# A change to a kernel

A Trainium2 kernel in raw Bass. Each change is traced through the code before it is run; then its result is given, and at the end why.

## The inputs

From the reference program:

~~~python
D_MODEL = 1024
BATCH = 1
SEQ = 512
DEPTH = 2
DEC_BATCH = 8
DEC_SEQ = 8
PAST_LEN = 2048
PAGE_SIZE = 128
N_A = DEPTH // 2
N_B = DEPTH - N_A
CONV_WIDTH = 31
D_FF = 4 * D_MODEL
PLE_DIM = 256
N_HEADS = 8
QK_NOPE = 128
QK_ROPE = 64
V_HEAD = 128
KV_LORA = 512
Q_LORA = 768
ROPE_THETA = 10000.0
Q_BLOCK = 128
EPS = 1e-6
SM_SCALE = (QK_NOPE + QK_ROPE) ** -0.5
kernel_name = 'yoco_conformer_mla_decoder_step'
_drawn_inputs = setup_inputs
def setup_inputs(seed: int = 0) -> dict:
    key = jax.random.key(seed)
    ks = iter(jax.random.split(key, 48))
    def nrm(shape, scale):
        return jax.random.normal(next(ks), shape, jnp.float32) * scale
    def gain(shape):
        return 1.0 + nrm(shape, 0.05)
    n_pages = PAST_LEN // PAGE_SIZE
    n_used = DEC_BATCH * n_pages
    n_phys = n_used + n_used // 4
    page_table = jax.random.permutation(next(ks), n_phys)[:n_used].reshape(DEC_BATCH, n_pages).astype(jnp.int32)
    return {
        'x_prompt': nrm((BATCH, SEQ, D_MODEL), 1.0),
        'x_sample': nrm((DEC_BATCH, DEC_SEQ, D_MODEL), 1.0),
        'state_conv': nrm((N_A, DEC_BATCH, CONV_WIDTH - 1, D_MODEL), 1.0),
        'cache_kv_latent': nrm((n_phys, PAGE_SIZE, KV_LORA), 1.0),
        'cache_k_rope': nrm((n_phys, PAGE_SIZE, QK_ROPE), 1.0),
        'page_table': page_table,
        'p_prompt': nrm((DEPTH, BATCH, SEQ, PLE_DIM), 1.0),
        'p_sample': nrm((DEPTH, DEC_BATCH, DEC_SEQ, PLE_DIM), 1.0),
        'norm_mix_pre': gain((DEPTH, D_MODEL)),
        'norm_mix_post': gain((DEPTH, D_MODEL)),
        'norm_ff_pre': gain((DEPTH, D_MODEL)),
        'norm_ff_post': gain((DEPTH, D_MODEL)),
        'conv_pw1': nrm((N_A, D_MODEL, 2 * D_MODEL), D_MODEL ** -0.5),
        'conv_dw': nrm((N_A, CONV_WIDTH, D_MODEL), CONV_WIDTH ** -0.5),
        'conv_dw_bias': nrm((N_A, D_MODEL), 0.01),
        'conv_ln_g': gain((N_A, D_MODEL)),
        'conv_ln_b': nrm((N_A, D_MODEL), 0.01),
        'conv_pw2': nrm((N_A, D_MODEL, D_MODEL), D_MODEL ** -0.5),
        'kv_in_norm': gain((D_MODEL,)),
        'w_dkv': nrm((D_MODEL, KV_LORA + QK_ROPE), D_MODEL ** -0.5),
        'kv_norm': gain((KV_LORA,)),
        'w_uk': nrm((KV_LORA, N_HEADS, QK_NOPE), KV_LORA ** -0.5),
        'w_uv': nrm((KV_LORA, N_HEADS, V_HEAD), KV_LORA ** -0.5),
        'w_dq': nrm((N_B, D_MODEL, Q_LORA), D_MODEL ** -0.5),
        'q_norm': gain((N_B, Q_LORA)),
        'w_uq': nrm((N_B, Q_LORA, N_HEADS * (QK_NOPE + QK_ROPE)), Q_LORA ** -0.5),
        'w_o': nrm((N_B, N_HEADS * V_HEAD, D_MODEL), (N_HEADS * V_HEAD) ** -0.5),
        'w_up': nrm((DEPTH, D_MODEL, D_FF), D_MODEL ** -0.5),
        'w_down': nrm((DEPTH, D_FF, D_MODEL), D_FF ** -0.5),
        'ple_proj': nrm((DEPTH, PLE_DIM, D_MODEL), PLE_DIM ** -0.5),
        'ple_gate': nrm((DEPTH, D_MODEL, D_MODEL), D_MODEL ** -0.5),
    }
def setup_inputs(seed=0):
    import zlib
    import numpy as np
    out = dict(_drawn_inputs(seed))
    spreads = {}
    factors = {'conv_dw_bias': 2.947, 'conv_ln_b': 6.042}
    for name, (base, spread) in spreads.items():
        noise = np.random.default_rng([zlib.crc32(name.encode()), seed]).standard_normal(out[name].shape)
        drawn = base * np.exp(spread * noise) if base else spread * noise
        out[name] = __import__('jax').numpy.asarray(drawn.astype(out[name].dtype))
    for name, factor in factors.items():
        out[name] = (out[name] * factor).astype(out[name].dtype)
    return out
~~~

## The kernel

This version passes the check below. Parts that the changes do not touch are left out, as marked.

~~~python
from contextlib import ExitStack
import numpy as np
import concourse.bass as bass
from concourse import mybir
F32 = mybir.dt.float32
F32R = mybir.dt.float32r
I32 = mybir.dt.int32
ACT = mybir.ActivationFunctionType
ALU = mybir.AluOpType
AX = mybir.AxisListType
P = 128
D = 1024
KT = D // P
TP, TS = 512, 64
T = TP + TS
H = T // 2
NS, TQ = 8, 8
CW = 31
FF = 4 * D
FC = 4
NCH = FF // P // FC
PLE = 256
NH, DN, DR, DV = 8, 128, 64, 128
CL, QL = 512, 768
PAGES, PAGE = 16, 128
EPS = 1e-6
SCALE = (DN + DR) ** -0.5
NEG = -1e30
RING, WRING = 4, 2
SLOT = 4 * (CL + DR)
WSLOT = 2048
VP = TP + CW - 1
VSQ = TQ + CW - 1
VW = VP + NS * VSQ
class Order:
    def __init__(self, keys):
        self.at = {k: n + 1 for n, k in enumerate(keys)}
    def __call__(self, *key):
        return self.at[key]
# ... lines 40 to 44 left out
PARTS, KIND = [], []
# ... lines 46 to 53 left out
LANDED = [16 * sum(PARTS[g % RING:g + 1:RING]) for g in range(len(PARTS))]
# ... lines 55 to 88 left out
BANKS = 4
# ... lines 90 to 98 left out
def decoder_step(nc, io):
    with ExitStack() as ctx:
        def sb(name, shape, dt=F32):
            return ctx.enter_context(nc.sbuf_tensor(name, shape, dt))
        def sem(name):
            return ctx.enter_context(nc.semaphore(name))
        bank = [ctx.enter_context(nc.psum_tensor(f"bank{i}", [P, 512], F32)) for i in range(8)]
        X = sb("X", [P, KT, T])
        AH, AL = sb("AH", [P, KT, T], F32R), sb("AL", [P, KT, T], F32R)
        BH, BL = sb("BH", [P, FC, T], F32R), sb("BL", [P, FC, T], F32R)
        Y = sb("Y", [P, KT, T])
        RAW = sb("RAW", [P, RING, SLOT])
        WH, WL = sb("WH", [P, WRING, WSLOT], F32R), sb("WL", [P, WRING, WSLOT], F32R)
        R1, R2 = sb("R1", [P, 2, H]), sb("R2", [P, 2, H])
        acc, sq = sb("acc", [P, 2, H]), sb("sq", [P, 2, H])
        scaled, prod = sb("scaled", [P, 2, H]), sb("prod", [P, 2, H])
        root = sb("root", [P, 2, H])
        ident, ones = sb("ident", [P, P]), sb("ones", [P, P])
# ... lines 117 to 120 left out
        S = sb("S", [P, 8064])
        V = S[:, 0:KT * VW].rearrange("p (m c) -> p m c", m=KT)
        v0 = KT * VW
        state_out = S[:, v0:v0 + 1024].rearrange("p (b c) -> p b c", b=2)
        x_stage = S[:, v0:v0 + D]
        taps_stage = RAW[:, 2, 0:D]
        state_stage = RAW[:, 3, 0:2 * D].rearrange("p (g n) -> p g n", g=2)
        yflat = Y[:, :, :].rearrange("p m t -> p (m t)")
        p_stage = S[:, 0:5 * PLE].rearrange("p (b c) -> p b c", b=5)
        QR = S[:, 0:2304].rearrange("p (j t) -> p j t", j=4)
# ... lines 131 to 141 stand in the diff
        vn = root[:, :, :].rearrange("p a b -> p (a b)")[:, 0:TP]
        ukT = acc[:, :, :].rearrange("p a b -> p (a b)")[:, 0:TP]
        PB = [prod[:, :, :].rearrange("p a b -> p (a b)")[:, 0:TP],
              scaled[:, :, :].rearrange("p a b -> p (a b)")[:, 0:TP]]
# ... lines 146 to 152 stand in the diff
        consts, ones_set, vecs, x_in, x_stage_in = sem("consts"), sem("ones_set"), sem("vecs"), sem("x_in"), sem("x_stage_in")
        turned, unturned = sem("turned"), sem("unturned")
        sq_done, acc_done, sum_done, root_done, rstd_done = (sem("sq_done"), sem("acc_done"), sem("sum_done"),
                                                             sem("root_done"), sem("rstd_done"))
        row_step = sem("row_step")
        a_hi, a_lo, x_done, sc_done = sem("a_hi"), sem("a_lo"), sem("x_done"), sem("sc_done")
        xg_done, y_out = sem("xg_done"), [sem("y_out0"), sem("y_out1")]
        out_sem = sem("out_sem")
# ... lines 161 to 166 left out
        conv_step, v_done, gate_sig = sem("conv_step"), sem("v_done"), sem("gate_sig")
# ... lines 168 to 172 left out
        relu_done, sq_relu, u_hi, u_lo = sem("relu_done"), sem("sq_relu"), sem("u_hi"), sem("u_lo")
# ... lines 174 to 180 left out
        def unit_end(phase, h):
            last = {"pw1": 2, "pw2": 2, "dkv": 1, "dq": 2, "uq": 2, "wo": 2, "gate0": 2, "gate1": 2,
# ... lines 183 to 186 left out
        read_before = {"sw": "pw1", "ff0": "pw2", "kv": "gate0", "mx": "dkv", "cq": "dq", "ff1": "wo"}
        gain_of = {"x0": "mix_pre0", "ff0": "ff_pre0", "g0": None, "kv": "kv_in", "mx": "mix_pre1",
                   "cq": "q_norm", "ff1": "ff_pre1", "g1": None, "sw": None}
        tokens = [(b * P, P) for b in range(4)] + [(TP, TS)]
        SLABS = {n: s for n, s, *_ in PHASES}
# ... lines 192 to 198 stand in the diff
                return x_done, XU(*key)
            if st == "sw":
                return sw_val, KT * h + m + 1
            return (ck_val, 4 * h + m + 1) if st == "ck" else (a_lo, A(*key))
        kvt_done, kvt_used = sem("kvt_done"), sem("kvt_used")
        v_mm, v_used, uk_mm, uk_used, ql_mm, ql_used = (sem("v_mm"), sem("v_used"), sem("uk_mm"), sem("uk_used"),
                                                        sem("ql_mm"), sem("ql_used"))
# ... lines 206 to 217 stand in the diff
        block = ctx.enter_context(nc.Block())
        def cache_loads(sp):
            g0 = RAW0["cache"]
            with sp.Fori(0, NS) as i:
                sp.dma_start(table[:], io["page_table"][bass.ds(i, 1), :]).then_inc(table_in, 16)
                sp.wait_ge(table_in, 16)
                sp.sem_clear(table_in)
                for j in range(RING):
                    pages = [sp.value_load(table[0:1, 4 * j + q:4 * j + q + 1], min_val=0,
                                           max_val=io["cache_kv_latent"].shape[0] - 1) for q in range(4)]
                    sp.wait_ge(pe_read_raw, 1 + j + RING * i)
                    sp.wait_ge(ones_set, 1)
# ... lines 230 to 240 stand in the diff
        def _(sp):
            def put(g, parts, dst_slot, i=None, per=0):
                for dst, src in parts:
                    sp.dma_start(dst, src).then_inc(landed[g % RING], 16)
            def slot(g, a, b):
                return RAW[:, g % RING, a:b]
            def cols(w, kt, c0, n):
                return w.rearrange("(k p) n -> p k n", p=P)[:, :, c0:c0 + n] if kt else None
            def free(g, i=0):
                kind, j = KIND[g - RING]
                if kind == "cache":
                    sp.wait_ge(pe_read_raw, 4 + j + 1)
# ... lines 253 to 263 left out
            def mlp(layer, phase):
                up = io["w_up"][layer].rearrange("(k p) (c n) -> p c k n", p=P, n=256)
                down = io["w_down"][layer].rearrange("(c k p) n -> p c k n", p=P, k=FC)
                g0, d0 = RAW0[phase], DENSE0[phase]
# ... lines 268 to 344 left out
            for j in range(6):
# ... lines 346 to 349 left out
                for n, h in enumerate(heads):
                    sp.dma_start(dst[:, :, n * (e1 - e0):(n + 1) * (e1 - e0)], uq[:, :, h, e0:e1])\
                        .then_inc(landed[g % RING], 16)
            for j in range(4):
                g = RAW0["kvh"] + j
                free(g)
                for n, w in enumerate((io["w_uk"], io["w_uv"])):
                    sp.dma_start(slot(g, 1024 * n, 1024 * n + 1024).rearrange("p (k n) -> p k n", k=4),
                                 w.rearrange("(k p) h n -> p k (h n)", p=P)[:, :, 256 * j:256 * j + 256])\
# ... lines 359 to 365 stand in the diff
                free(g)
                sp.dma_start(slot(g, 0, WSLOT).rearrange("p (k n) -> p k n", k=4),
                             io["w_uv"].rearrange("(k p) h n -> p k (h n)", p=P)[:, :, 512 * j:512 * j + 512])\
                    .then_inc(landed[g % RING], 16)
            dense("wo", io["w_o"][0], KT, 256)
            sp.wait_ge(a_lo, A("o", 1, NH - 1))
            load_p(1)
# ... lines 373 to 378 stand in the diff
            g, k, j = dense_slabs[d]
            return 1024 if (k, j) == ("dkv", 2) else floats.get(k, 2048)
        def landed_at(d):
            g = dense_slabs[d][0]
            return landed[g % RING], LANDED[g]
# ... lines 384 to 389 left out
        def _(act):
# ... lines 391 to 468 left out
            for h in range(2):
# ... lines 470 to 473 left out
                for m in range(KT):
# ... lines 475 to 478 left out
                    nc.scalar.activation(prod[:, n % 2, :], scaled[:, SC("sw", h, m) % 2, :], ACT.Sigmoid,
                                         bias=gain("ln_b", m), scale=gain("ln_g", m)).then_inc(sw_sig, 1)
# ... lines 481 to 495 left out
            def mlp(layer):
# ... lines 497 to 517 left out
                for e in range(4):
                    kt, part = e // 2, e % 2
# ... lines 520 to 592 left out
            for hd in range(NH):
# ... lines 594 to 599 left out
                def exp(qb):
# ... lines 601 to 605 left out
                    nc.scalar.activation(PB[n % 2][:, 0:w], bank[4 + n % 2][:, 0:w], ACT.Exp, scale=SCALE,
                                         bias=tiny[:, c + 1:c + 2], accum_out=tiny[:, c + 2:c + 3]).then_inc(s_exp, 1)
# ... lines 608 to 624 left out
                pt(2)
                pt(3)
                act.wait_ge(pv_mm, hd + 1)
# ... lines 628 to 643 stand in the diff
            for hd in range(NH):
                if hd % 4 == 0:
                    hi(DENSE0["uv"] + hd // 4 + 1)
                act.wait_ge(uv_mm, hd + 1)
                nc.scalar.activation(AH[:, hd, TP:T], bank[hd % 4][:, 0:TS], ACT.Copy).then_inc(a_hi, 1)
# ... lines 649 to 667 left out
        def _(pool):
# ... lines 669 to 673 left out
            def add(st, h, m, src, own=True):
# ... lines 675 to 684 left out
                else:
                    pool.wait_ge(acc_done, ACC(st, h, m - 1))
                    nc.gpsimd.tensor_tensor(acc[:, h, :], acc[:, h, :], src, ALU.add).then_inc(acc_done, 1)
            def scale(st, h, m, src):
# ... lines 689 to 693 left out
                    pool.wait_ge(s, v)
                nc.gpsimd.tensor_tensor(scaled[:, SC(st, h, m) % 2, :], src, R2[:, h, :], ALU.mult).then_inc(sc_done, 1)
# ... lines 696 to 703 stand in the diff
                for m in range(KT):
                    add("x0", h, m, None)
            pool.wait_ge(unturned_v, 13)
            pool.wait_ge(unturned_a, 13)
            with pool.Fori(0, 2) as i:
                for j in range(4):
# ... lines 710 to 712 left out
                    nc.gpsimd.tensor_tensor(vm[:, 0, CW - 1:CW - 1 + H], scaled[:, 0, :], prod[:, 0, :], ALU.mult)\
                        .then_inc(v_done, 1)
# ... lines 715 to 788 left out
            nc.gpsimd.tensor_copy(CS[:, :, :], CK[:, :, TP:T]).then_inc(cs_done, 1)
            lo_steps("uq")
            lo_steps("kvh")
            lo_steps("uv")
# ... lines 793 to 806 stand in the diff
            def link(ins):
                steps[0] += 1
                ins.then_inc(dve_step, 1)
                dve.wait_ge(dve_step, steps[0])
# ... lines 811 to 926 left out
            def mlp(layer):
# ... lines 928 to 944 left out
                for e in range(4):
                    kt, part = e // 2, e % 2
# ... lines 947 to 1007 left out
            def rotate(n, t):
                dve.wait_ge(rot_done, n + 1)
                for b, c0, c1 in ((6, 0, TP), (7, TP, T)):
                    nc.vector.tensor_tensor(flat["prod"][:, c0:c1], bank[b][:, 0:c1 - c0], SIN[:, c0:c1], ALU.mult)\
                        .then_inc(rope_step, 1)
                nc.vector.tensor_tensor(t, t, COS, ALU.mult).then_inc(rope_step, 1)
                dve.wait_ge(rope_step, 4 * n + 3)
                nc.vector.tensor_tensor(t, t, flat["prod"][:, 0:T], ALU.add).then_inc(rope_step, 1)
# ... lines 1016 to 1018 left out
            for n, (h, m) in enumerate(pairs + pairs[:8]):
                u = UNIT0["uq"] + n
                dve.wait_ge(unit_done, u + 1)
                dst = half(Y, m, h) if n < 16 else half(QR, m, h)
                nc.vector.tensor_copy(dst, bank[u % BANKS][:, 0:H]).then_inc(bank_free, 1)
# ... lines 1024 to 1032 stand in the diff
                dve.wait_ge(v_mm, hd + 1)
                if hd:
                    dve.wait_ge(pv_mm, hd)
# ... lines 1036 to 1039 left out
                nc.vector.tensor_copy(ukT, bank[2][:, 0:CL]).then_inc(uk_used, 1)
# ... lines 1041 to 1044 left out
                def top(qb):
# ... lines 1046 to 1055 left out
                def norm(qb):
# ... lines 1057 to 1061 left out
                    nc.vector.tensor_scalar(PB[n % 2][:, 0:w], PB[n % 2][:, 0:w], tiny[:, c + 3:c + 4], None,
                                            ALU.mult).then_inc(p_ready, 1)
# ... lines 1064 to 1068 left out
                top(3)
                norm(2)
                norm(3)
                dve.wait_ge(a_hi, A("o", 0, hd))
                nc.vector.tensor_tensor(AL[:, hd, 0:TP], bank[7][:, 0:TP], AH[:, hd, 0:TP].bitcast(F32), ALU.subtract)\
# ... lines 1074 to 1123 stand in the diff
            for hd in range(NH):
                dve.wait_ge(a_hi, A("o", 1, hd))
                nc.vector.tensor_tensor(AL[:, hd, TP:T], bank[hd % 4][:, 0:TS], AH[:, hd, TP:T].bitcast(F32),
                                        ALU.subtract).then_inc(a_lo, 1)
# ... lines 1128 to 1136 left out
        def _(pe):
            def three(out, wsl, hl, first, last, kslices):
                (wh, wl), (xh, xl) = wsl, hl
                nc.tensor.matmul(out, wh, xh, start=first, stop=False)
                nc.tensor.matmul(out, wh, xl, start=False, stop=False)
                return nc.tensor.matmul(out, wl, xh, start=False, stop=last)
# ... lines 1143 to 1198 left out
                    ins = nc.tensor.transpose(dst[:, 0:NG], flat["prod"][0:NG, 0:P], ident[0:NG, 0:NG])
# ... lines 1200 to 1236 left out
            for e, (m, g) in enumerate(STATES):
# ... lines 1238 to 1240 left out
                for q in range(4):
                    if m is None:
                        rows = V[:, 4 * g + q, TP:VP]
                    else:
                        a = VP + (4 * g + q) * VSQ + TQ
                        rows = V[:, m, a:a + CW - 1]
# ... lines 1247 to 1255 left out
            def mlp(layer):
# ... lines 1257 to 1284 left out
                for e in range(4):
                    kt, part = e // 2, e % 2
# ... lines 1287 to 1318 left out
            for j in range(6):
# ... lines 1320 to 1333 left out
                if j < 5:
# ... lines 1335 to 1339 left out
                    for c in range(4):
                        nc.tensor.transpose(bank[4][0:n, c * P:(c + 1) * P], CK[:, c, t0:t0 + n], ident[:, :])
                    nc.tensor.transpose(bank[5][0:n, 0:DR], KR[0:DR, t0:t0 + n], ident[0:DR, 0:DR])\
                        .then_inc(kv_turned, 1)
            pe.wait_ge(bank_free, freed(u - 1))
            for j in range(4):
# ... lines 1346 to 1354 stand in the diff
            for hd in range(NH):
                d = DENSE0["kvh"] + hd // 2
                slot = RAW[:, (RAW0["kvh"] + hd // 2) % RING]
# ... lines 1358 to 1392 left out
                def scores(qb):
                    n, w = 4 * hd + qb, (qb + 1) * P
                    if n >= 2:
                        pe.wait_ge(s_exp, n - 1)
                    r0 = DR * (hd % 2)
                    q = slice(qb * P, (qb + 1) * P)
                    dst = bank[4 + n % 2][:, 0:w]
                    nc.tensor.matmul(dst, Y[:, hd, q], kT[:, 0:w], start=True, stop=False)
                    nc.tensor.matmul(dst, QR[r0:r0 + DR, hd // 2, q], KR[r0:r0 + DR, 0:w], start=False, stop=True)\
                        .then_inc(s_mm, 1)
                def turn(qb):
                    n = 4 * hd + qb
                    pe.wait_ge(p_ready, n + 1)
                    if n:
                        pe.wait_ge(pt_used, n)
                    for k in range(qb + 1):
                        ins = nc.tensor.transpose(bank[6][:, k * P:(k + 1) * P], PB[n % 2][:, k * P:(k + 1) * P],
                                                  ident[:, :])
                    ins.then_inc(pt_mm, 1)
# ... lines 1412 to 1426 left out
                                           start=k == 0, stop=k == 3)
                ins.then_inc(pv_mm, 1)
# ... lines 1429 to 1490 stand in the diff
                if hd % 4 == 0:
                    slab_ready(d)
# ... lines 1493 to 1521 left out
_OUTS = [("y_prompt", (1, TP, D)), ("y_sample", (NS, TQ, D)), ("new_conv_prompt", (1, 1, CW - 1, D)),
         ("new_conv_sample", (1, NS, CW - 1, D)), ("new_kv_prompt", (1, TP, CL)), ("new_kr_prompt", (1, TP, DR)),
         ("new_kv_sample", (NS, TQ, CL)), ("new_kr_sample", (NS, TQ, DR))]
def shape_constants():
# ... lines 1526 to 1533 stand in the diff
    ang = (pos[None, :] * freqs.astype(np.float32)[:, None]).astype(np.float32)
    c[:, 320:320 + T] = np.tile(np.cos(ang), (P // hd, 1))
    c[:, 896:896 + T] = np.tile(np.sin(ang), (P // hd, 1))
# ... lines 1537 to 1541 left out
def kernel(**inputs):
# ... lines 1543 to 1545 left out
    arrays, io = {}, {}
    for name in _INS:
        a = np.ascontiguousarray(inputs[name])
        arrays[f"in_{name}"] = a
        io[name] = nc.dram_tensor(f"in_{name}", a.shape, mybir.dt.from_np(a.dtype), kind="ExternalInput").ap()
    arrays["in_consts"] = shape_constants()
    io["consts"] = nc.dram_tensor("in_consts", (P, 1600), F32, kind="ExternalInput").ap()
    for name, shape in _OUTS:
        io[name] = nc.dram_tensor(f"out_{name}", shape, F32, kind="ExternalOutput").ap()
# ... lines 1555 to 1557 left out
~~~

## The check

Each version is built for the chip and then run in the instruction-level simulator with its race detector on. The run must end, and the outputs must be finite and agree with the reference within bounds. A version can fail by a data race, a semaphore race, a deadlock, NaN or inf, wrong values, a read of memory that it has not written, or a refusal by the build. The simulator fills memory that was never written with NaN and refuses most reads of bytes that still belong to an earlier tile. The race detector takes semaphore waits and drains, with what follows from them, as order. Queue order serves between TensorE's matmuls and transposes, except in the row-tile case below; on another engine it does not order a compute instruction's write after an earlier compute instruction's read, whatever the distance. It also counts as data races, when nothing orders them, two engines on one PSUM bank and 32-partition quadrant, reads included; two matmuls from different row tiles of one tiling mode into one bank and quadrant; and two Pool instructions in which different Q7 cores both read or both write the same 16 partitions, the cores being counted from each operand's start partition. A wait on an engine's compute instruction covers its earlier compute instructions. Most reads of SBUF or PSUM bytes last written under another tensor's name are refused, padding included.

## Change 1, to the kernel above

~~~diff
--- before.py
+++ after.py
@@ -131,11 +131,11 @@
         KR = S[:, 2304:2880]
         QLAT = S[:, 2880:4928].rearrange("p (c q) -> p c q", c=4)
         CS = S[:, 4928:5184].rearrange("p (c t) -> p c t", c=4)
-        QRS = S[0:DR, 5184:5696]
+        QRS = S[:, 5184:5696]
         CK = S[:, 5696:8000].rearrange("p (c t) -> p c t", c=4)
         PT = S[:, 5696:7744].rearrange("p (k q) -> p k q", k=4)
-        KTS = S[:, 5696:6976].rearrange("p (b c) -> p b c", b=2)
-        PS = S[:, 6976:8064].rearrange("p (k q) -> p k q", k=17)
+        SPT = S[:, 5696:5952].rearrange("p (k q) -> p k q", k=4)
+        OUT, OUTN = S[0:64, 5952:6464], S[0:64, 6464:6976]
         COS, SIN, ROT = S[:, 2880:3456], S[:, 3456:4032], S[:, 4032:4160]
         kv_stage = S[:, 4160:4736]
         kT = sq[:, :, :].rearrange("p a b -> p (a b)")[:, 0:TP]
@@ -146,7 +146,7 @@
         flat = {n: t[:, :, :].rearrange("p a b -> p (a b)") for n, t in
                 (("prod", prod), ("scaled", scaled), ("sq", sq), ("root", root), ("acc", acc))}
         cmask = R2[:, :, :].rearrange("p a b -> p (a b)")[:, 0:P]
-        nmask = R2[:, :, :].rearrange("p a b -> p (a b)")[0:TQ, P:P + 64]
+        nmask = R2[:, :, :].rearrange("p a b -> p (a b)")[0:64, P:P + TQ]
         landed = [sem(f"landed{i}") for i in range(RING)]
         hi_done, lo_done, w_used, pe_read_raw = sem("hi_done"), sem("lo_done"), sem("w_used"), sem("pe_read_raw")
         unit_done, bank_free = sem("unit_done"), sem("bank_free")
@@ -192,7 +192,9 @@
         KR_STEP = 7
         STATES = [(m, g) for m in range(KT) for g in range(2)] + [(None, 0), (None, 1)]
         NORM_OF = {"sw": "lv"}
-        SM = 13
+        SM = Order([("mask",), ("new_top",)] + [(w, j) for j in range(4) for w in ("top", "bias", "sum", "out")]
+                   + [("recip",), ("scale",)])
+        NSM = len(SM.at)
         def scaled_read(key):
             st, h, m = key
             if st in ("y0", "m0", "y1", "m1"):
@@ -206,12 +208,13 @@
         s_mm, s_masked, s_max, s_exp, s_rec, p_ready = (sem("s_mm"), sem("s_masked"), sem("s_max"), sem("s_exp"),
                                                         sem("s_rec"), sem("p_ready"))
         pt_mm, pt_used, pv_mm = sem("pt_mm"), sem("pt_used"), sem("pv_mm")
-        table_in, page_mm, page_c, page_r, qk_mm, new_in, new_nat, new_nat_c = (
-            sem("table_in"), sem("page_mm"), sem("page_c"), sem("page_r"), sem("qk_mm"), sem("new_in"),
-            sem("new_nat"), sem("new_nat_c"))
-        sm_step, max_t, max_b, den_b, prob, out_mm, lat_out = (sem("sm_step"), sem("max_t"), sem("max_b"),
-                                                               sem("den_b"), sem("prob"), sem("out_mm"), sem("lat_out"))
-        new_mm, dve_step = sem("new_mm"), sem("dve_step")
+        table_in, page_mm, key_hi, key_lo, score_mm, new_in, q_hi, q_lo = (
+            sem("table_in"), sem("page_mm"), sem("key_hi"), sem("key_lo"), sem("score_mm"), sem("new_in"), sem("q_hi"),
+            sem("q_lo"))
+        new_mm, new_nat, new_nat_c, sm_step, exp_done, spt_mm, spt_c, out_mm, lat_out = (
+            sem("new_mm"), sem("new_nat"), sem("new_nat_c"), sem("sm_step"), sem("exp_done"), sem("spt_mm"),
+            sem("spt_c"), sem("out_mm"), sem("lat_out"))
+        dve_step, dup_set, seen, qsr_zero = sem("dve_step"), sem("dup_set"), sem("seen"), sem("qsr_zero")
         qrs_mm, qrs_c, uv_mm, y_turned, y_copied_v, y_copied_a = (sem("qrs_mm"), sem("qrs_c"), sem("uv_mm"),
                                                                   sem("y_turned"), sem("y_copied_v"), sem("y_copied_a"))
         table = sb("table", [1, PAGES], I32)
@@ -230,11 +233,12 @@
                     if j == 0:
                         sp.wait_ge(lo_done, DENSE0["kvh"] + 4)
                     for q in range(4):
-                        dst = RAW[:, (g0 + j) % RING, 576 * q:576 * q + 576].rearrange("p (a c) -> p a c", a=1)
-                        sp.dma_start(dst[:, :, 0:CL],
+                        dst = RAW[:, (g0 + j) % RING].rearrange("p (a c) -> p a c", a=1)
+                        sp.dma_start(dst[:, :, q * CL:(q + 1) * CL],
                                      io["cache_kv_latent"].rearrange("n p c -> p n c")[:, bass.ds(pages[q], 1)])\
                             .then_inc(landed[(g0 + j) % RING], 16)
-                        sp.dma_start(dst[:, :, CL:CL + DR],
+                        r = 4 * CL + DR * (q // 2 + 2 * (q % 2))
+                        sp.dma_start(dst[:, :, r:r + DR],
                                      io["cache_k_rope"].rearrange("n p c -> p n c")[:, bass.ds(pages[q], 1)])\
                             .then_inc(landed[(g0 + j) % RING], 16)
         @block.sync
@@ -359,7 +363,7 @@
                         .then_inc(landed[g % RING], 16)
             sp.wait_ge(sc_done, SC("cq", 1, 5))
             sp.dma_start(cmask, io["consts"][:, 128:256]).then_inc(consts, 16)
-            sp.dma_start(nmask, io["consts"][0:TQ, 256:320]).then_inc(consts, 16)
+            sp.dma_start(nmask, io["consts"][0:64, 256:264]).then_inc(consts, 16)
             cache_loads(sp)
             for j in range(2):
                 g = RAW0["uv"] + j
@@ -373,6 +377,18 @@
             mlp(1, "mlp1")
             ple(1, "ple1")
             dense("gate1", io["ple_gate"][1], KT, 256)
+        scratch = flat["acc"]
+        NK, NKR = scratch[:, 0:32].rearrange("p (c t) -> p c t", c=4), scratch[0:DR, 32:40]
+        SN, PN = scratch[0:64, 64:72], scratch[0:64, 72:80]
+        TOP, NM, ALPHA, PSUMS, SUMQ = (scratch[0:64, 80 + 8 * k:88 + 8 * k] for k in range(5))
+        QS = flat["prod"][:, 0:256].rearrange("p (c q) -> p c q", c=4)
+        QSR = flat["prod"][:, 256:384].rearrange("p (r q) -> p r q", r=2)
+        NEWC, NPT = flat["sq"][0:TQ, 0:CL], flat["root"][0:TQ, 0:64]
+        SP = flat["scaled"][0:64, 0:512]
+        rope_bank = bank[3][:, 0:256].rearrange("p (a b) -> p a b", a=4)
+        DUP = flat["sq"][:, 0:256].rearrange("p (e c) -> p e c", e=2)
+        def col(t, j):
+            return t[:, j:j + 1]
         dense_slabs = [(g, k, j) for g, (k, j) in enumerate(KIND) if k != "cache"]
         floats = {"ple0": 2048, "ple1": 2048, "uq": 1536}
         def slab_size(d):
@@ -628,16 +644,55 @@
                 if hd == 0:
                     act.wait_ge(unit_done, unit_end("uq", 1))
                 nc.scalar.activation(AH[:, hd, 0:TP], bank[7][:, 0:TP], ACT.Copy).then_inc(a_hi, 1)
-            with act.Fori(0, NS) as i:
-                for kt in range(16):
-                    act.wait_ge(page_mm, kt + 1 + 16 * i)
-                    act.wait_ge(qk_mm, kt + 1 + 16 * i)
-                    nc.scalar.activation(KTS[:, kt % 2, 0:CL], bank[4 + kt % 2][:, 0:CL], ACT.Copy).then_inc(page_c, 1)
-                act.wait_ge(new_nat, 1 + i)
-                nc.scalar.activation(flat["sq"][0:TQ, 0:CL], bank[3][0:TQ, 0:CL], ACT.Copy).then_inc(new_nat_c, 1)
-                act.wait_ge(sm_step, 11 + SM * i)
-                nc.scalar.activation(PS[:, 0:16, :], PS[:, 0:16, :], ACT.Exp, scale=SCALE).then_inc(prob, 1)
-                nc.scalar.activation(PS[0:TQ, 16, :], PS[0:TQ, 16, :], ACT.Exp, scale=SCALE).then_inc(prob, 1)
+            def key(c, n):
+                act.wait_ge(page_mm, c + 1 + 5 * n)
+                if c == 0:
+                    act.wait_ge(score_mm, n + 1)
+                dst, src = (BH[:, c, 0:TP], bank[4 + c][:, 0:TP]) if c < 4 else (BH[:, :, TP:T], rope_bank)
+                nc.scalar.activation(dst, src, ACT.Copy).then_inc(key_hi, 1)
+            def queries(i):
+                act.wait_ge(new_in, 5 + 5 * i)
+                act.wait_ge(score_mm, 1 + 4 * i)
+                nc.scalar.activation(AH[:, 0:4, TP:T], QS, ACT.Copy).then_inc(q_hi, 1)
+                nc.scalar.activation(AH[:, 4:6, TP:T], QSR, ACT.Copy).then_inc(q_hi, 1)
+            def new_values(i):
+                act.wait_ge(new_nat, 2 + i)
+                nc.scalar.activation(NEWC, bank[4][0:TQ, 0:CL], ACT.Copy).then_inc(new_nat_c, 1)
+            def slab(j, i, last):
+                act.wait_ge(sm_step, SM("bias", j) + NSM * i)
+                nc.scalar.activation(SP, bank[0][0:64, :], ACT.Exp, scale=SCALE, bias=col(NM, j), accum_out=col(PSUMS, j))\
+                    .then_inc(exp_done, 1)
+                if j == 0:
+                    nc.scalar.activation(PN, SN, ACT.Exp, scale=SCALE, bias=col(NM, 0), accum_out=col(PSUMS, 4))\
+                        .then_inc(exp_done, 1)
+                else:
+                    nc.scalar.activation(col(ALPHA, j), col(NM, j - 1), ACT.Exp, scale=-1.0, bias=col(NM, j))\
+                        .then_inc(exp_done, 1)
+                if not last:
+                    for c in range(3):
+                        key(c, j + 1 + 4 * i)
+                act.wait_ge(spt_mm, j + 1 + 4 * i)
+                act.wait_ge(pe_read_raw, 4 + j + 4 * i)
+                nc.scalar.activation(SPT, bank[1][:, 0:256].rearrange("p (k q) -> p k q", k=4), ACT.Copy)\
+                    .then_inc(spt_c, 1)
+                if j == 0:
+                    nc.scalar.activation(NPT, bank[1][0:TQ, 256:320], ACT.Copy).then_inc(spt_c, 1)
+                if not last:
+                    for c in range(3, 5):
+                        key(c, j + 1 + 4 * i)
+            def sequence(i, last):
+                for j in range(4):
+                    slab(j, i, last and j == 3)
+                if not last:
+                    queries(i + 1)
+                    new_values(i + 1)
+            queries(0)
+            for c in range(5):
+                key(c, 0)
+            new_values(0)
+            with act.Fori(0, NS - 1) as i:
+                sequence(i, False)
+            sequence(NS - 1, True)
             act.wait_ge(lat_out, 1 + NS)
             hi(DENSE0["uv"])
             nc.scalar.activation(BH[:, :, 0:TP], QLAT[:, :, :], ACT.Copy).then_inc(b_hi, 1)
@@ -696,8 +751,8 @@
             nc.gpsimd.memset(ones[:], 1.0).then_inc(ones_set, 1)
             nc.gpsimd.memset(eps[:], EPS).then_inc(ones_set, 1)
             nc.gpsimd.memset(V[:, :, 0:CW - 1], 0.0).then_inc(ones_set, 1)
-            for s, n in ((bank_free, BANKS), (w_used, WRING), (v_done, 3), (u_lo, 2), (qk_mm, 2), (page_c, 2),
-                         (page_r, 2), (lat_out, 1)):
+            for s, n in ((bank_free, BANKS), (w_used, WRING), (v_done, 3), (u_lo, 2), (key_lo, 5), (score_mm, 1), (new_nat, 1),
+                         (lat_out, 1)):
                 pool.sem_inc(s, n)
             lo(0)
             for h in range(2):
@@ -793,14 +848,6 @@
             lo_steps("wo")
             after_mixer("y1", "x3")
             mlp(1)
-        scratch = flat["acc"]
-        NK, NKR = scratch[:, 0:32].rearrange("p (c t) -> p c t", c=4), scratch[0:DR, 32:40]
-        MX0, MX1, MB = scratch[:, 64:128], scratch[:, 128:192], scratch[:, 192:256]
-        LS, LI, SN = scratch[:, 256:320], scratch[:, 320:384], scratch[0:TQ, 384:448]
-        MROW, DIAG = scratch[0:64, 448:449], scratch[0:64, 450:514]
-        QS = flat["prod"][:, 0:256].rearrange("p (c q) -> p c q", c=4)
-        QSR = flat["prod"][0:DR, 256:320]
-        NEWC = flat["sq"][0:TQ, 0:CL]
         @block.vector
         def _(dve):
             steps = [0]
@@ -1024,9 +1071,12 @@
             dve.wait_ge(bank_free, freed(UNIT0["uq"] + 23))
             for j in range(4):
                 rotate(1 + j, QR[:, j, :])
+            for e in range(2):
+                for r in range(2):
+                    nc.vector.tensor_copy(DUP[:, e, DR * r:DR * r + DR], ident[:, DR * e:DR * e + DR]).then_inc(dup_set, 1)
             dve.wait_ge(qrs_mm, 1)
             nc.vector.tensor_copy(QRS.rearrange("p (s h t) -> p h s t", s=NS, h=NH),
-                                  bank[5][0:DR, 0:512].rearrange("p (h s t) -> p h s t", s=NS, h=NH)).then_inc(qrs_c, 1)
+                                  bank[5][:, 0:512].rearrange("p (h s t) -> p h s t", s=NS, h=NH)).then_inc(qrs_c, 1)
             dve.wait_ge(consts, 48)
             dve.wait_ge(kv_out, 32 * 5)
             for hd in range(NH):
@@ -1074,50 +1124,80 @@
                     .then_inc(a_lo, 1)
             dve.wait_ge(cs_done, 1)
             dve.wait_ge(ql_used, NH)
-            with dve.Fori(0, NS) as i:
-                dve.wait_ge(lat_out, 1 + i)
+            def gather(i):
+                dve.wait_ge(new_nat, i + 1)
                 nc.vector.tensor_copy(NK, CS[:, :, bass.ds(TQ * i, TQ)]).then_inc(new_in, 1)
                 nc.vector.tensor_copy(NKR, KR[0:DR, bass.ds(TP + TQ * i, TQ)]).then_inc(new_in, 1)
                 nc.vector.tensor_copy(QS, QLAT[:, :, bass.ds(64 * i, 64)]).then_inc(new_in, 1)
-                nc.vector.tensor_copy(QSR, QRS[:, bass.ds(64 * i, 64)]).then_inc(new_in, 1)
-                for kt in range(16):
-                    dve.wait_ge(page_mm, kt + 1 + 16 * i)
-                    dve.wait_ge(qk_mm, kt + 1 + 16 * i)
-                    nc.vector.tensor_copy(KTS[0:DR, kt % 2, CL:CL + P], bank[6 + kt % 2][0:DR, 0:P]).then_inc(page_r, 1)
-                def step(n, ins):
-                    ins.then_inc(sm_step, 1)
+                for r in range(2):
+                    rows = slice(DR * r, DR * r + DR)
+                    nc.vector.tensor_copy(QSR[rows, r, :], QRS[rows, bass.ds(64 * i, 64)]).then_inc(new_in, 1)
+            def queries(i):
+                dve.wait_ge(q_hi, 2 + 2 * i)
+                nc.vector.tensor_tensor(AL[:, 0:4, TP:T], QS, AH[:, 0:4, TP:T].bitcast(F32), ALU.subtract)\
+                    .then_inc(q_lo, 1)
+                nc.vector.tensor_tensor(AL[:, 4:6, TP:T], QSR, AH[:, 4:6, TP:T].bitcast(F32), ALU.subtract)\
+                    .then_inc(q_lo, 1)
+            def key(c, n):
+                dve.wait_ge(key_hi, c + 1 + 5 * n)
+                dst, part, src = (BL[:, c, 0:TP], BH[:, c, 0:TP], bank[4 + c][:, 0:TP]) if c < 4 else \
+                    (BL[:, :, TP:T], BH[:, :, TP:T], rope_bank)
+                nc.vector.tensor_tensor(dst, src, part.bitcast(F32), ALU.subtract).then_inc(key_lo, 1)
+            def step(ins):
+                ins.then_inc(sm_step, 1)
+            def new_top(i):
                 dve.wait_ge(new_mm, 1 + i)
-                step(1, nc.vector.tensor_tensor(SN, bank[2][0:TQ, 0:64], nmask, ALU.add))
-                dve.wait_ge(qk_mm, 16 + 2 + 16 * i)
-                for b, mx in ((0, MX0), (1, MX1)):
-                    step(2 + b, nc.vector.tensor_reduce(mx, bank[b][:, 0:512].rearrange("p (k q) -> p q k", q=64), AX.X,
-                                                        ALU.max))
-                dve.wait_ge(sm_step, 3 + SM * i)
-                step(4, nc.vector.tensor_tensor(MX0, MX0, MX1, ALU.max))
-                dve.wait_ge(sm_step, 4 + SM * i)
-                step(5, nc.vector.tensor_tensor(MX0[0:TQ], MX0[0:TQ], SN, ALU.max))
-                dve.wait_ge(max_t, 1 + i)
-                step(6, nc.vector.tensor_reduce(MROW, bank[6][0:64, 0:P], AX.X, ALU.max))
-                dve.wait_ge(sm_step, 6 + SM * i)
-                step(7, nc.vector.tensor_scalar(DIAG, ident[0:64, 0:64], MROW, None, ALU.mult))
-                dve.wait_ge(max_b, 1 + i)
-                step(8, nc.vector.tensor_copy(MB, bank[7][:, 0:64]))
-                dve.wait_ge(sm_step, 8 + SM * i)
-                for b in range(2):
-                    step(9 + b, nc.vector.tensor_tensor(
-                        PS[:, 8 * b:8 * b + 8, :], bank[b][:, 0:512].rearrange("p (k q) -> p k q", q=64),
-                        MB.rearrange("p (a q) -> p a q", a=1).to_broadcast([P, 8, 64]), ALU.subtract))
-                step(11, nc.vector.tensor_tensor(PS[0:TQ, 16, :], SN, MB[0:TQ], ALU.subtract))
-                dve.wait_ge(prob, 2 + 2 * i)
-                step(12, nc.vector.tensor_reduce(LS, PS[:, 0:16, :].rearrange("p k q -> p q k"), AX.X, ALU.add))
-                dve.wait_ge(den_b, 1 + i)
-                step(13, nc.vector.reciprocal(LI, bank[6][:, 0:64]))
-                dve.wait_ge(sm_step, 13 + SM * i)
+                step(nc.vector.tensor_tensor(SN, bank[3][0:64, 256:264], nmask, ALU.add))
+                dve.wait_ge(sm_step, SM("mask") + NSM * i)
+                step(nc.vector.tensor_reduce(col(TOP, 4), SN, AX.X, ALU.max))
+            def slab(j, i, last):
+                if j == 3 and not last:
+                    gather(i + 1)
+                dve.wait_ge(score_mm, j + 2 + 4 * i)
+                step(nc.vector.tensor_reduce(col(TOP, j), bank[0][0:64, :], AX.X, ALU.max))
+                dve.wait_ge(sm_step, SM("top", j) + NSM * i)
+                if j == 0:
+                    step(nc.vector.tensor_scalar(col(NM, 0), col(TOP, 0), col(TOP, 4), -SCALE, ALU.max, ALU.mult))
+                else:
+                    step(nc.vector.tensor_scalar(col(NM, j), col(TOP, j), -SCALE, col(NM, j - 1), ALU.mult, ALU.min))
+                if not last:
+                    for c in range(5):
+                        key(c, j + 1 + 4 * i)
+                    if j == 3:
+                        queries(i + 1)
+                dve.wait_ge(exp_done, 2 * j + 2 + 8 * i)
+                if j == 0:
+                    step(nc.vector.tensor_tensor(col(SUMQ, 0), col(PSUMS, 0), col(PSUMS, 4), ALU.add))
+                    dve.wait_ge(pe_read_raw, 5 + j + 4 * i)
+                    step(nc.vector.tensor_copy(OUT, bank[2][0:64, :]))
+                else:
+                    step(nc.vector.tensor_scalar(col(SUMQ, j), col(SUMQ, j - 1), col(ALPHA, j), col(PSUMS, j),
+                                                 ALU.mult, ALU.add))
+                    dve.wait_ge(pe_read_raw, 5 + j + 4 * i)
+                    dve.wait_ge(sm_step, SM("sum", j) + NSM * i)
+                    step(nc.vector.scalar_tensor_tensor(out=OUT, in0=OUT, scalar=col(ALPHA, j), in1=bank[2][0:64, :],
+                                                        op0=ALU.mult, op1=ALU.add))
+            def sequence(i, last):
+                for j in range(4):
+                    slab(j, i, last and j == 3)
+                step(nc.vector.reciprocal(col(SUMQ, 4), col(SUMQ, 3)))
+                dve.wait_ge(sm_step, SM("recip") + NSM * i)
+                step(nc.vector.tensor_scalar(OUTN, OUT, col(SUMQ, 4), None, ALU.mult))
+                if not last:
+                    new_top(i + 1)
                 dve.wait_ge(out_mm, 1 + i)
-                nc.vector.tensor_tensor(QLAT[:, :, bass.ds(64 * i, 64)],
-                                        bank[3][:, 0:256].rearrange("p (c q) -> p c q", c=4),
-                                        LI.rearrange("p (a q) -> p a q", a=1).to_broadcast([P, 4, 64]), ALU.mult)\
-                    .then_inc(lat_out, 1)
+                nc.vector.tensor_copy(QLAT[:, :, bass.ds(64 * i, 64)],
+                                      bank[6][:, 0:256].rearrange("p (c q) -> p c q", c=4)).then_inc(lat_out, 1)
+            nc.vector.memset(QSR, 0.0).then_inc(qsr_zero, 1)
+            dve.wait_ge(qsr_zero, 1)
+            gather(0)
+            queries(0)
+            for c in range(5):
+                key(c, 0)
+            new_top(0)
+            with dve.Fori(0, NS - 1) as i:
+                sequence(i, False)
+            sequence(NS - 1, True)
             dve.wait_ge(b_hi, 9)
             nc.vector.tensor_tensor(BL[:, :, 0:TP], QLAT[:, :, :], BH[:, :, 0:TP].bitcast(F32), ALU.subtract)\
                 .then_inc(b_lo, 1)
@@ -1346,9 +1426,10 @@
                 rot(1 + j, QR[:, j, :])
             pe.wait_ge(rope_step, 20)
             pe.wait_ge(kv_staged, 10)
+            pe.wait_ge(dup_set, 4)
             for h in range(NH):
                 e = h % 2
-                ins = nc.tensor.matmul(bank[5][0:DR, h * TS:(h + 1) * TS], ident[:, e * DR:(e + 1) * DR],
+                ins = nc.tensor.matmul(bank[5][:, h * TS:(h + 1) * TS], DUP[:, e, :],
                                        QR[:, h // 2, TP:T], start=True, stop=True)
             ins.then_inc(qrs_mm, 1)
             pe.wait_ge(qrs_c, 1)
@@ -1429,62 +1510,95 @@
             pe.wait_ge(a_lo, A("o", 0, NH - 1))
             pe.wait_ge(ql_used, NH)
             g0 = RAW0["cache"]
-            with pe.Fori(0, NS) as i:
-                pe.wait_ge(lat_out, 1 + i)
-                def page(kt):
-                    j, q = kt // 4, kt % 4
-                    if q == 0:
-                        pe.wait_ge(landed[(g0 + j) % RING], LANDED[g0 + j] + 128 * i)
-                    pe.wait_ge(page_c, kt + 1 + 16 * i)
-                    pe.wait_ge(page_r, kt + 1 + 16 * i)
-                    src = RAW[:, (g0 + j) % RING, q * 576:(q + 1) * 576]
-                    for c in range(4):
-                        nc.tensor.transpose(bank[4 + kt % 2][:, c * P:(c + 1) * P], src[:, c * P:(c + 1) * P], ident[:, :])
-                    nc.tensor.transpose(bank[6 + kt % 2][0:DR, 0:P], src[:, CL:CL + DR], ident[:, :]).then_inc(page_mm, 1)
-                def score(kt):
-                    pe.wait_ge(page_c, kt + 3 + 16 * i)
-                    pe.wait_ge(page_r, kt + 3 + 16 * i)
-                    dst = bank[kt // 8][:, (kt % 8) * 64:(kt % 8 + 1) * 64]
-                    for c in range(4):
-                        nc.tensor.matmul(dst, KTS[:, kt % 2, c * P:(c + 1) * P], QS[:, c, :],
-                                         start=c == 0, stop=False)
-                    nc.tensor.matmul(dst, KTS[0:DR, kt % 2, CL:CL + P], QSR, start=False,
-                                     stop=True).then_inc(qk_mm, 1)
-                page(0)
-                pe.wait_ge(new_in, 4 + 4 * i)
-                for kt in range(16):
-                    if kt < 15:
-                        page(kt + 1)
-                    score(kt)
+            def page_slab(j, c):
+                src = RAW[:, (g0 + j) % RING]
+                if c < 4:
+                    for q in range(4):
+                        ins = nc.tensor.transpose(bank[4 + c][:, q * P:(q + 1) * P],
+                                                  src[:, q * CL + c * P:q * CL + (c + 1) * P], ident[:, :])
+                else:
+                    for q in range(2):
+                        a = 4 * CL + q * P
+                        ins = nc.tensor.transpose(bank[3][:, q * P:(q + 1) * P], src[:, a:a + P], ident[:, :])
+                ins.then_inc(page_mm, 1)
+            def keys(j, i, cs):
+                if 0 in cs:
+                    pe.wait_ge(landed[(g0 + j) % RING], LANDED[g0 + j] + 128 * i)
+                for c in cs:
+                    pe.wait_ge(key_lo, c + 1 + 5 * j + 20 * i)
+                    if j == 1 and c == 2:
+                        pe.wait_ge(lat_out, 1 + i)
+                    if j == 1 and c == 0:
+                        pe.wait_ge(new_nat_c, 1 + i)
+                    page_slab(j, c)
+            def new_keys(i):
+                pe.wait_ge(new_in, 5 + 5 * i)
+                pe.wait_ge(key_lo, 10 + 20 * i)
+                dst = bank[3][0:64, 256:264]
                 for c in range(4):
-                    nc.tensor.matmul(bank[2][0:TQ, 0:64], NK[:, c, :], QS[:, c, :], start=c == 0,
-                                     stop=False)
-                nc.tensor.matmul(bank[2][0:TQ, 0:64], NKR, QSR, start=False, stop=True)\
-                    .then_inc(new_mm, 1)
+                    nc.tensor.matmul(dst, QS[:, c, :], NK[:, c, :], start=c == 0, stop=False)
+                nc.tensor.matmul(dst, QSR[0:DR, 0, :], NKR, start=False, stop=True).then_inc(new_mm, 1)
                 for c in range(4):
-                    ins = nc.tensor.transpose(bank[3][0:TQ, c * P:(c + 1) * P], NK[:, c, :], ident[:, :])
+                    ins = nc.tensor.transpose(bank[4][0:TQ, c * P:(c + 1) * P], NK[:, c, :], ident[:, :])
                 ins.then_inc(new_nat, 1)
-                pe.wait_ge(sm_step, 5 + SM * i)
-                nc.tensor.transpose(bank[6][:, 0:P], scratch[:, 64:192], ident[:, :]).then_inc(max_t, 1)
-                pe.wait_ge(sm_step, 7 + SM * i)
-                nc.tensor.matmul(bank[7][:, 0:64], ones[0:64, :], DIAG, start=True, stop=True).then_inc(max_b, 1)
-                pe.wait_ge(prob, 2 + 2 * i)
-                pe.wait_ge(new_nat_c, 1 + i)
+            def scores(j, i):
+                pe.wait_ge(key_lo, 10 + 5 * j + 20 * i)
+                if j == 0:
+                    pe.wait_ge(q_lo, 2 + 2 * i)
                 for c in range(4):
-                    dst = bank[3][:, c * 64:(c + 1) * 64]
-                    nc.tensor.matmul(dst, NEWC[:, c * P:(c + 1) * P], PS[0:TQ, 16, :], start=True, stop=False)
-                    for kt in range(16):
-                        src = RAW[:, (g0 + kt // 4) % RING, (kt % 4) * 576:(kt % 4 + 1) * 576]
-                        ins = nc.tensor.matmul(dst, src[:, c * P:(c + 1) * P], PS[:, kt, :], start=False, stop=kt == 15)
-                        if c == 3 and kt % 4 == 3 and kt < 15:
-                            ins.then_inc(pe_read_raw, 1)
+                    three(bank[0][0:64, 0:512], (AH[:, c, TP:T], AL[:, c, TP:T]), (BH[:, c, 0:TP], BL[:, c, 0:TP]),
+                          c == 0, False, None)
+                for r in range(2):
+                    ins = three(bank[0][0:64, 256 * r:256 * r + 256].rearrange("p (a b) -> p a b", a=4),
+                                (AH[:, 4 + r, TP:T], AL[:, 4 + r, TP:T]), (BH[:, :, TP:T], BL[:, :, TP:T]),
+                                False, r == 1, None)
+                ins.then_inc(score_mm, 1)
+            def turn(j, i):
+                pe.wait_ge(exp_done, (2 if j == 0 else 2 * j + 1) + 8 * i)
+                pe.sem_inc(seen, 1)
+                for k in range(4):
+                    ins = nc.tensor.transpose(bank[1][:, k * 64:(k + 1) * 64], SP[:, k * P:(k + 1) * P],
+                                              ident[0:64, 0:64])
+                if j == 0:
+                    ins = nc.tensor.transpose(bank[1][0:TQ, 256:320], PN, ident[0:64, 0:64])
+                ins.then_inc(spt_mm, 1)
+            def values(j, i):
+                pe.wait_ge(spt_c, (j + 2 if j else 2) + 5 * i)
+                dst = bank[2][0:64, 0:512]
+                if j == 0:
+                    pe.wait_ge(new_nat_c, 1 + i)
+                    pe.wait_ge(sm_step, SM("new_top") + NSM * i)
+                    nc.tensor.matmul(dst, NPT, NEWC, start=True, stop=False)
+                else:
+                    pe.wait_ge(sm_step, SM("out", j - 1) + NSM * i)
+                src = RAW[:, (g0 + j) % RING]
+                for k in range(4):
+                    ins = nc.tensor.matmul(dst, SPT[:, k, :], src[:, k * CL:(k + 1) * CL], start=j > 0 and k == 0,
+                                           stop=k == 3)
+                ins.then_inc(pe_read_raw, 1)
+            def sequence(i, last):
+                for j in range(4):
+                    scores(j, i)
+                    nj, ni = (j + 1, i) if j < 3 else (0, i + 1)
+                    if not (last and j == 3):
+                        keys(nj, ni, range(3))
+                    turn(j, i)
+                    if not (last and j == 3):
+                        keys(nj, ni, range(3, 5))
+                    values(j, i)
+                if not last:
+                    new_keys(i + 1)
+                pe.wait_ge(sm_step, SM("scale") + NSM * i)
+                pe.sem_inc(seen, 1)
+                for c in range(4):
+                    ins = nc.tensor.transpose(bank[6][:, c * 64:(c + 1) * 64], OUTN[:, c * P:(c + 1) * P],
+                                              ident[0:64, 0:64])
                 ins.then_inc(out_mm, 1)
-                pe.wait_ge(sm_step, 12 + SM * i)
-                nc.tensor.matmul(bank[6][:, 0:64], ones[:, :], LS, start=True, stop=False)
-                nc.tensor.matmul(bank[6][:, 0:64], ones[0:TQ, :], PS[0:TQ, 16, :], start=False, stop=True)\
-                    .then_inc(den_b, 1)
-                pe.wait_ge(out_mm, 1 + i)
-                pe.sem_inc(pe_read_raw, 1)
+            keys(0, 0, range(5))
+            new_keys(0)
+            with pe.Fori(0, NS - 1) as i:
+                sequence(i, False)
+            sequence(NS - 1, True)
             pe.wait_ge(b_lo, 9)
             for hd in range(NH):
                 d = DENSE0["uv"] + hd // 4
@@ -1526,8 +1640,8 @@
     c = np.zeros((P, 1600), np.float32)
     c[:, 0:P] = np.eye(P)
     c[:, P:2 * P] = np.where(np.arange(P)[None, :] <= np.arange(P)[:, None], 0.0, NEG)
-    new = np.where(np.arange(TQ)[:, None] <= np.arange(TQ)[None, :], 0.0, NEG)
-    c[0:TQ, 256:320] = np.tile(new, (1, NH))
+    new = np.where(np.arange(TQ)[None, :] <= np.arange(TQ)[:, None], 0.0, NEG)
+    c[0:64, 256:264] = np.tile(new, (NH, 1))
     hd = DR // 2
     freqs = (np.float32(1.0) / np.float32(10000.0) ** (np.arange(hd, dtype=np.float32) / np.float32(hd)))
     pos = np.concatenate([np.arange(TP), np.tile(PAGES * PAGE + np.arange(TQ), NS)]).astype(np.float32)
~~~

### Trace

1. Hunks in order.
- Views: `QRS` grows to 128 partitions; `SPT`, `OUT` and `OUTN` replace `KTS`/`PS` in `S`. `nmask` becomes [64, 8].
- `SM` becomes an `Order`; semaphores are replaced.
- Cache loads: latents at `q * CL`, ropes at `4 * CL + DR * (q // 2 + 2 * (q % 2))`.
- The mask DMA changes shape; scratch views move up, with `DUP` in `sq`.
- ACT: new `key`, `queries`, `new_values`, `slab`. Pool: new seeds.
- DVE: `DUP` copies, a 128-row `QRS`, an online softmax.
- PE: banks 0 (scores), 1 (turned probabilities), 2 (values), 3 (rope and new scores), 4–7 (keys; 4 also new latents, 6 also the output).
- Constants: the mask is transposed.

2. Slot geometry. `SLOT` = 4*(512+64) = 2304. Latents take 0:2048; rope offsets for q=0..3 are 2048, 2176, 2112, 2240, so the end is 2304. The two 128-column transposes give bank 3 columns 0:128 = q0 over q2, and 128:256 = q1 over q3. `QSR[rows, r, :]` is nonzero only in rows 64r:64r+64, after `memset(QSR, 0.0)` and `wait_ge(qsr_zero, 1)`. So r=0 adds q0,q1 to score columns 0:256 and r=1 adds q2,q3 to 256:512. This matches the latent order q*128.

3. `DUP`. DVE writes four blocks (`dup_set` 4) and PE waits 4. `DUP[:, e, :]` holds identity columns 64e:64e+64 twice, so bank 5 gets the rope query in both halves and `QRS` is written on all 128 rows. `sq` had norm users before; DVE has already waited for the uq units, which need the finished norm. `kT` later reuses `sq`; its writing lines are left out, but PE issues that production after its `qrs_c` wait.

4. Seeds. `key_lo` 5, `score_mm` 1, `new_nat` 1, `lat_out` 1. Could an engine's increment race Pool's? PE `keys(0,0)` waits `key_lo` 1, before DVE can add any. ACT `key(0,0)` waits `score_mm` 1 before PE can score. `gather(0)` waits `new_nat` 1 before `new_keys(0)`. PE `keys(1,0)` waits `lat_out` 1 before the first output. Each seed precedes the others by causality.

5. Key banks, n = 4i+j. PE waits `c + 1 + 5 * j + 20 * i`: n=1, c=0 needs 6, which is seed 5 plus DVE's key(0,0). At n=31, c=4 it needs 160, the last subtraction of n=30. `key_hi` orders ACT before DVE on each bank. ACT's `score_mm` wait of n+1 means score n-1 is finished, so `BH` is free; DVE's `BL` write follows through `key_hi`. `scores` waits 10+5j+20i, all five parts of n. Prefill readers of `BH` precede page_mm in PE order.

6. Bank 3. `new_keys(i)` waits `key_lo` 10+20i, so rope reads are over. DVE then reads 256:264 in `new_top`. Does PE write rope of n=4i+1 meanwhile? That write follows `turn(0, i)`, which waits `exp_done` 2+8i; ACT reached it after `SM("bias", 0)` = 4, later than mask = 1. Closed.

7. Banks 4 and 6. New latents enter bank 4 after the same key wait; `keys(1, i)` c=0 waits `new_nat_c` 1+i, after ACT's read. For bank 6, keys of (0, i+1) are already there when the output is turned. PE first waits `SM("scale")` = 20 + 20i, which follows DVE's five `key` calls in slab 3. The next bank 6 write, `keys(1, i+1)` c=2, waits `lat_out` 2+i, met by seed 1 plus i+1 outputs. Closed.

8. Banks 0, 1, 2. Bank 0: DVE top, then ACT exp after bias, then PE's next score after `turn`'s exp wait (2, then 3, 5, 7). Bank 1: `spt_c` is 2 for j=0 and 3, 4, 5 after, five a sequence, and `values` waits it before the next turn. Bank 2: `values(j)` waits out(j-1); j=0 waits new_top, which follows the previous scale. DVE reads bank 2 after `pe_read_raw` 5+j+4i. With 4 earlier increments, `values(0,0)` gives 5 and `values(3,7)` gives 36. SP's unchanged 1+j+4i is `values(j, i-1)`. The hidden part of `free` is left out, so it decides nothing here.

9. Accumulation. c=0 starts over the full 512 columns of bank 0; the rope groups use start False. Columns 0:256 never get stop True. The Trainium skill says `last_mm` has no observable effect on hardware, so sums stand on a chip. In bank 2, j=0 starts with `NPT`/`NEWC` and adds pages; j>0 starts at k=0.

10. DVE self hazards. Steps run 1 mask, 2 new_top, then 3..18, 19 recip, 20 scale. bias(j) waits top(j), covering `NM` j-1. sum(j) reads `SUMQ` j-1, covered by the same wait. out(j) waits sum(j), covering out(j-1). recip reads `SUMQ` 3 after that wait; scale waits recip, covering out(3). The Trainium skill warns that the DRAIN does not secure such a read, and every one has its wait. `gather(i+1)` overwrites `QS`, which DVE's `queries(i)` read: PE's score waited `q_lo` and DVE waits `score_mm`. `OUT` at j=0 is overwritten after scale's read, with a top(0) self-wait between.

11. ACT buffers. `SP` is rewritten after `spt_mm` of the previous slab; `SPT` and `NPT` after `pe_read_raw` 4+j+4i. `NEWC(i+1)` follows the wait of 7+4i, past `values(0,i)`. `queries(i+1)` overwrites `AH` after `score_mm` 5+4i, seed plus all four scores; DVE's `AL` write follows `q_hi`. `NM` is rewritten only after `exp_done` 8+8i.

12. Deadlock, at j=3 of i=0. DVE: gather(1) (`new_nat` 2, present), top, bias, keys n=4, then queries(1). ACT must finish slab 3 first: exp, keys 0–2, `spt_mm` 4, `pe_read_raw` 7, copy, keys 3–4. PE supplies keys 0–2, the turn after `exp_done` 7, keys 3–4, values. None needs DVE's sum(3). Slab 0 of i=1 needs SP at `pe_read_raw` 5, met long before. `new_keys(1)` needs `new_in` 10 and `key_lo` 30: seed 5 plus 25. ACT `new_values(1)` needs `new_nat` 3. `out_mm` follows scale, and DVE issues scale before waiting. The last sequence drops keys, gather and queries on all three engines alike.

13. Values and operands. `NM` is minus SCALE times the running maximum; `ALPHA` = exp(NM_j - NM_{j-1}), the right rescale. Mask rows are (h,t) with key <= query allowed, matching `QRS` and `QLAT`. PE outputs are 64 rows by at most 512 columns. Two-input DVE operations have at most one PSUM input and start at partition 0; the `QSR` copies keep 64 to 64. Scratch columns end at 120.

14. No fault follows from the printed lines. The riskiest access is the output transpose into bank 6 over keys of the next sequence, closed by `pe.wait_ge(sm_step, SM("scale") + NSM * i)` and `pe.wait_ge(lat_out, 1 + i)`. The forecast is that the version passes, with residual doubt over the left-out lines around `sq` and `free`.

Verdict before the run: it passes the check (chance of passing: 82 in 100).

### Result

The version passed the check.

## Why change 1 passed

A near version failed with a data race:

~~~text
PsumBankConflict: PSUM bank conflict (core 0): PE WRITE(bank0) and the earlier PE WRITE(bank0) both use PSUM bank 0, partitions 0-31, and nothing orders them: the earlier instruction is PE instruction #6634 and engine PE is only synchronized with PE instructions through #6610. PSUM collision: two Tensor Engine matmuls from different row tiles (stationary operands at SBUF partitions 0 and 64, tiling mode 64x128) write the same PSUM bank quadrant (partitions 0-63 and 0-63) without ordering. The PE array runs different row tiles of one tiling mode concurrently; on trn2 this is NRT error 1004 (PSUM_COLLISION) at 4 or more fp32 columns per matmul and silently wrong sums at 1-2 columns.
[cut]
~~~

From that version to this one (the hunks that bear on the fault; 2 others are left out):

~~~diff
--- before.py
+++ after.py
@@ -383,5 +383,5 @@
         TOP, NM, ALPHA, PSUMS, SUMQ = (scratch[0:64, 80 + 8 * k:88 + 8 * k] for k in range(5))
         QS = flat["prod"][:, 0:256].rearrange("p (c q) -> p c q", c=4)
-        QSR = flat["prod"][:, 256:320]
+        QSR = flat["prod"][:, 256:384].rearrange("p (r q) -> p r q", r=2)
         NEWC, NPT = flat["sq"][0:TQ, 0:CL], flat["root"][0:TQ, 0:64]
         SP = flat["scaled"][0:64, 0:512]
@@ -652,8 +652,8 @@
                 nc.scalar.activation(dst, src, ACT.Copy).then_inc(key_hi, 1)
             def queries(i):
-                act.wait_ge(new_in, 4 + 4 * i)
+                act.wait_ge(new_in, 5 + 5 * i)
                 act.wait_ge(score_mm, 1 + 4 * i)
                 nc.scalar.activation(AH[:, 0:4, TP:T], QS, ACT.Copy).then_inc(q_hi, 1)
-                nc.scalar.activation(AH[:, 4, TP:T], QSR, ACT.Copy).then_inc(q_hi, 1)
+                nc.scalar.activation(AH[:, 4:6, TP:T], QSR, ACT.Copy).then_inc(q_hi, 1)
             def new_values(i):
                 act.wait_ge(new_nat, 2 + i)
@@ -1130,10 +1130,12 @@
                 nc.vector.tensor_copy(NKR, KR[0:DR, bass.ds(TP + TQ * i, TQ)]).then_inc(new_in, 1)
                 nc.vector.tensor_copy(QS, QLAT[:, :, bass.ds(64 * i, 64)]).then_inc(new_in, 1)
-                nc.vector.tensor_copy(QSR, QRS[:, bass.ds(64 * i, 64)]).then_inc(new_in, 1)
+                for r in range(2):
+                    rows = slice(DR * r, DR * r + DR)
+                    nc.vector.tensor_copy(QSR[rows, r, :], QRS[rows, bass.ds(64 * i, 64)]).then_inc(new_in, 1)
             def queries(i):
                 dve.wait_ge(q_hi, 2 + 2 * i)
                 nc.vector.tensor_tensor(AL[:, 0:4, TP:T], QS, AH[:, 0:4, TP:T].bitcast(F32), ALU.subtract)\
                     .then_inc(q_lo, 1)
-                nc.vector.tensor_tensor(AL[:, 4, TP:T], QSR, AH[:, 4, TP:T].bitcast(F32), ALU.subtract)\
+                nc.vector.tensor_tensor(AL[:, 4:6, TP:T], QSR, AH[:, 4:6, TP:T].bitcast(F32), ALU.subtract)\
                     .then_inc(q_lo, 1)
             def key(c, n):
@@ -1187,4 +1189,6 @@
                 nc.vector.tensor_copy(QLAT[:, :, bass.ds(64 * i, 64)],
                                       bank[6][:, 0:256].rearrange("p (c q) -> p c q", c=4)).then_inc(lat_out, 1)
+            nc.vector.memset(QSR, 0.0).then_inc(qsr_zero, 1)
+            dve.wait_ge(qsr_zero, 1)
             gather(0)
             queries(0)
@@ -1523,5 +1527,5 @@
                 for c in cs:
                     pe.wait_ge(key_lo, c + 1 + 5 * j + 20 * i)
-                    if j == 0 and c == 2:
+                    if j == 1 and c == 2:
                         pe.wait_ge(lat_out, 1 + i)
                     if j == 1 and c == 0:
@@ -1546,7 +1550,6 @@
                           c == 0, False, None)
                 for r in range(2):
-                    rows = slice(DR * r, DR * r + DR)
                     ins = three(bank[0][0:64, 256 * r:256 * r + 256].rearrange("p (a b) -> p a b", a=4),
-                                (AH[rows, 4, TP:T], AL[rows, 4, TP:T]), (BH[rows, :, TP:T], BL[rows, :, TP:T]),
+                                (AH[:, 4 + r, TP:T], AL[:, 4 + r, TP:T]), (BH[:, :, TP:T], BL[:, :, TP:T]),
                                 False, r == 1, None)
                 ins.then_inc(score_mm, 1)
~~~

The easiest place to break was the rope part of `scores`, two groups that both write `bank[0][0:64, ...]`. The near version took `rows = slice(DR * r, DR * r + DR)`, so r=0 had its stationary operand at partition 0 and r=1 at partition 64. The message names exactly that: row tiles at partitions 0 and 64, tiling mode 64x128, bank 0, partitions 0-63. Disjoint columns do not help. The rule is in the check's statement and the message, and the Trainium skill's PSUM page agrees: queue order does not serve across row tiles of one tiling mode that write one bank and quadrant.

This version passes `AH[:, 4 + r, TP:T]` and `BH[:, :, TP:T]`, all 128 partitions, so each matmul spans every row and no second row tile exists. `nc.vector.memset(QSR, 0.0)` with the wait on `qsr_zero`, and copies only into `QSR[rows, r, :]`, make the other half add zero.

A second line also mattered. The near version waited `lat_out` at `j == 0 and c == 2`. In `sequence(0)` PE would reach `keys(0, 1, ...)` needing 2, while only the seed 1 stands and the output transposes come later on PE: a deadlock (not run, since the conflict stopped it first). Now the wait is at `j == 1`.

On a chip. No chip run of this version is shown, and a pass in the simulator leaves that open.

The trace in hindsight. The forecast was right. No step asked about row tiles. Step 2 recorded the zero half of `QSR` and used it only for values, so the near version's fault was not ruled out by argument. Step 7 did close the other real risk, bank 6, with `SM("scale")` = 20 + 20i and `lat_out` 2+i; step 12 traced the cross-engine cycle correctly.

Step 13 is false in "PE outputs are 64 rows by at most 512 columns": the key transposes and the output transposes into bank 6 write 128 partitions, and the new latents write 8 (`bank[4][0:TQ, ...]`).

Step 3 rested on left-out lines for `kT`, and step 8 left `free` open; the pass settles both for the simulator only. The other numbers recount correctly.

To carry over. When a contraction is split into partition halves that write one PSUM bank and quadrant, check the start partition of each stationary operand: halves at 0 and 64 are different row tiles, which TensorE queue order does not separate, while zero-padded operands over all 128 partitions are not.
